# A change to a kernel

A Trainium2 kernel in Tile. Each change is traced through the code before it is run; then its result is given, and at the end why.

## The inputs

From the reference program:

~~~python
D_MODEL = 1024
BATCH = 1
SEQ = 2048
DEPTH = 1
N_HEADS = 16
HEAD_DIM = D_MODEL // N_HEADS
N_MIXERS = 2
CHUNK = 64
LEFT_CHUNKS = 8
BAND = (LEFT_CHUNKS + 1) * CHUNK
REL_CLIP = 128
N_REL = (CHUNK - 1) + REL_CLIP + 1
Q_BLOCK = 128
D_FF = int(math.ceil(D_MODEL * 8 / 3 / 256) * 256)
N_A_LAYERS = (DEPTH + N_MIXERS - 1) // N_MIXERS
RMS_EPS = 1e-6
kernel_name = "hybrid_chunkattn_stickbreak_trunk"
_drawn_inputs = setup_inputs
def setup_inputs(seed: int = 0) -> dict:
    key = jax.random.key(seed)
    ks = jax.random.split(key, 12)
    d, f = D_MODEL, D_FF
    nrm = lambda k, shape, fan: jax.random.normal(k, shape, jnp.float32) * (fan ** -0.5)
    gain = lambda k: 1.0 + 0.02 * jax.random.normal(k, (DEPTH, d), jnp.float32)
    return {
        "x": jax.random.normal(ks[0], (BATCH, SEQ, d), jnp.float32),
        "g_pre_mix": gain(ks[1]),
        "g_post_mix": gain(ks[2]),
        "w_qkv": nrm(ks[3], (DEPTH, d, 3 * d), d),
        "w_o": nrm(ks[4], (DEPTH, d, d), d),
        "rel_bias": 0.5 * jax.random.normal(ks[5], (N_A_LAYERS, N_HEADS, N_REL), jnp.float32),
        "g_pre_ffn": gain(ks[6]),
        "g_post_ffn": gain(ks[7]),
        "w_gate": nrm(ks[8], (DEPTH, d, f), d),
        "w_up": nrm(ks[9], (DEPTH, d, f), d),
        "w_down": nrm(ks[10], (DEPTH, f, d), f),
    }
def setup_inputs(seed=0):
    import zlib
    import numpy as np
    out = dict(_drawn_inputs(seed))
    spreads = {}
    factors = {'g_post_mix': 3.414, 'g_pre_ffn': 3.305, 'g_post_ffn': 4.957}
    for name, (base, spread) in spreads.items():
        noise = np.random.default_rng([zlib.crc32(name.encode()), seed]).standard_normal(out[name].shape)
        drawn = base * np.exp(spread * noise) if base else spread * noise
        out[name] = __import__('jax').numpy.asarray(drawn.astype(out[name].dtype))
    for name, factor in factors.items():
        out[name] = (out[name] * factor).astype(out[name].dtype)
    return out
~~~

## The kernel

This version passes the check below. Parts that the changes do not touch are left out, as marked.

~~~python
from collections import deque
from contextlib import ExitStack
import concourse.bass as bass
import concourse.tile as tile
from concourse import mybir
from concourse._compat import with_exitstack
from concourse.masks import make_identity
F32 = mybir.dt.float32
F32R = mybir.dt.float32r
AF = mybir.ActivationFunctionType
ALU = mybir.AluOpType
PSUM = bass.MemoryType.PSUM
DRAM = bass.MemoryType.DRAM
P = 128
D = 1024
SEQ = 2048
# ... lines 17 to 19 left out
KT = D // P
HALF = 512
GROUP = 2 * HALF
NG = SEQ // GROUP
NF = DFF // P
# ... lines 25 to 29 left out
BLOCKS = ("B11", "B21", "T1", "T2", "B22", "T3", "T4")
FACTOR = {"B11": "A11", "B21": "A12", "T1": "S1", "T2": "S2", "B22": "S4", "T3": "S3", "T4": "A22"}
BLOCK_AT = {"A11": 0, "A21": 1, "A22": 2, "A12": 3}
C512 = 0.216
# ... lines 34 to 48 left out
):
    nc = tc.nc
    pe, act, dve, pool, sp = nc.tensor, nc.scalar, nc.vector, nc.gpsimd, nc.sync
    const = ctx.enter_context(tc.tile_pool(name="const", bufs=1))
    dram = ctx.enter_context(tc.tile_pool(name="dram", bufs=1, space=DRAM))
    wp = ctx.enter_context(tc.tile_pool(name="wp", bufs=2))
    hp = ctx.enter_context(tc.tile_pool(name="hp", bufs=2))
    xp = ctx.enter_context(tc.tile_pool(name="xp", bufs=2))
    ps = ctx.enter_context(tc.tile_pool(name="ps", bufs=2, space=PSUM))
# ... lines 58 to 64 left out
    sp.dma_start(gt, gains)
    PRE_MIX, POST_MIX, PRE_FFN, POST_FFN = range(4)
    x1_d = [dram.tile([P, KT, HALF], F32, name=f"x1_{i}") for i in range(2 * NG)]
    attn_d = [[dram.tile([P, HALF], F32, name=f"attn_{p}_{i}") for p in range(NPAIR)] for i in range(2 * NG)]
    khist_d = [[dram.tile([P, 2, HALF], F32, name=f"kh_{p}_{g}") for p in range(NPAIR)] for g in range(NG - 1)]
    vhist_d = [[dram.tile([P, 4, 256], F32, name=f"vh_{j}_{g}") for j in range(NPAIR // 2)] for g in range(NG - 1)]
    y_d = [dram.tile([P, KT, HALF], F32, name=f"y_{i}") for i in range(2)]
    a_d = [{n: dram.tile([P, NF // 2, HALF], F32, name=f"a{n}_{g}") for n in BLOCKS} for g in range(NG)]
# ... lines 73 to 76 left out
    with tc.tile_pool(name="extp", bufs=1) as extp:
        ext = extp.tile([NH, EXT], F32, name="ext")
        dve.memset(ext, 0.0)
        sp.dma_start(ext[:, 64 : 64 + N_REL], rel_bias)
# ... lines 81 to 83 left out
        )
        sp.dma_start(ext_d, ext)
    plan, roomy = [], set()
    for g in range(NG):
        plan += [w_a[n] for n in range(3 * NPAIR // 2)]
        plan += [w_o[c] for c in range(4)] * 2
        if g == 0:
            roomy |= set(range(len(plan) - 6, len(plan) + 2))
    ready = []
    def w_tile(name):
        return tuple(wp.tile([P, 1024], F32R, tag=t, name=f"{t}_{name}", bufs=4) for t in ("whi", "wlo"))
    def split_part(hi, lo, raw):
        act.activation(hi, raw, AF.Copy)
        dve.tensor_tensor(lo, raw, hi.bitcast(F32), op=ALU.subtract)
    def fetch():
        n = len(ready)
        if n == len(plan):
            return
        tiles = [w_tile(f"{n}_{c}") for c in range(2)]
        raw = None
        if n in roomy:
            raw = phase["ap"].tile([P, 4 * HALF], F32, tag="q", name=f"raw_{n}", bufs=2)
            sp.dma_start(raw, plan[n])
# ... lines 107 to 121 stand in the diff
            self.tiles = tiles
        def part(self, which, k, c):
            n = (k % 4) * 256
            return self.tiles[k // 4][which][:, n + c.start : n + c.stop]
        def hi(self, k, c=slice(0, 256)):
            return self.part(0, k, c)
        def lo(self, k, c=slice(0, 256)):
            return self.part(1, k, c)
    def take(ahead=True):
        n = taken[0]
        taken[0] += 1
        if len(ready) == n:
            fetch()
        if ahead:
            fetch()
        return Slab(ready[n])
    def dense_bank(n, wide=False):
        if "psf" in phase and n % 2:
            return phase["psf"].tile([P, HALF], F32, tag="pd", name="mm", bufs=6)
        if wide and n % 2:
            return phase["psa"].tile([P, 4, P], F32, tag="tt", name="mm", bufs=2).rearrange("p a b -> p (a b)")
        return ps.tile([P, HALF], F32, tag="mm", name="mm")
    def products(pt, a_hi, a_lo, b_hi, b_lo, first, last, go_on=False):
        pe.matmul(pt, a_hi, b_hi, start=first, stop=False, skip_group_check=go_on)
        pe.matmul(pt, a_hi, b_lo, start=False, stop=False, skip_group_check=go_on)
        pe.matmul(pt, a_lo, b_hi, start=False, stop=last, skip_group_check=go_on)
    later = deque()
    credit = [0.0]
    def tick(w):
        credit[0] += w
        while later and credit[0] >= later[0][0]:
            cost, step = later.popleft()
            credit[0] -= cost
            step()
        if not later:
            credit[0] = 0.0
    def drain():
        while later:
            later.popleft()[1]()
    def pause(w):
        return [(w, lambda: None)]
    turn = [0]
    def scratch(name):
        n = turn[0] % 9
        if "fp" in phase:
            turn[0] += 1
        if "fp" in phase and n >= 4:
            return phase["fp"].tile([P, HALF], F32, tag="tmp", name=name, bufs=5)
        return xp.tile([P, 640], F32, tag="sc", name=name, bufs=4)
    def narrow(name):
        return scratch(name)[:, :HALF]
# ... lines 173 to 176 left out
    def add_square(src, total, first, eng=dve, sq=None):
        if first:
            act.activation(total, src, AF.Square)
            return
        if sq is None:
            sq = scratch("sq")[:, : src.shape[-1]]
        act.activation(sq, src, AF.Square)
        eng.tensor_tensor(total, total, sq, op=ALU.add)
    def rstd_steps(total, dst, wait=8.0, keep=None, bank=None):
        nb = total.shape[-1] // P
        bank = bank or norm_bank
        r = {}
        def by_token():
            pt = bank("pssq")
            for b in range(nb):
                pe.matmul(pt[:, 0, b : b + 1], total[:, b * P : b * P + P], ones[:, 0:1], start=True, stop=True)
            m = const.tile([P, 4], F32, tag="ms", name="ms", bufs=2)
            dve.tensor_scalar(m[:, :nb], pt[:, 0, :nb], 1.0 / D, EPS, op0=ALU.mult, op1=ALU.add)
            r[0] = const.tile([P, 4], F32, tag="rs", name="rs", bufs=2) if keep is None else keep
            pool.tensor_tensor(r[0][:, :nb], m[:, :nb], neg_half.to_broadcast([P, nb]), op=ALU.pow)
        return [(1.0, by_token)] + pause(wait) + [(1.0, lambda: spread(r[0], dst, bank))]
    def norm_bank(name):
        return ps.tile([P, 4, P], F32, tag="mm", name=name)
    def spread(r, dst, bank=norm_bank):
# ... lines 201 to 205 left out
    class Prep:
# ... lines 207 to 213 left out
        def load(self, w=1.6):
            def one(k):
                def go():
                    if k == 0:
                        self.buffer()
                    sp.dma_start(self.t[:, k, :], self.src[:, k, :])
                    add_square(self.t[:, k, :], self.total, k == 0)
                return w, go
            return [one(k) for k in range(KT)]
        def rstd(self, wait=8.0, bank=None):
            return [(0.0, lambda: later.extendleft(reversed(rstd_steps(self.total, self.r, wait, bank=bank))))]
# ... lines 225 to 243 left out
        def split(self, w=1.0, odd=None):
            def one(k):
                def go():
                    if k == 0:
                        self.ht = Cols(self.s)
                        hts[self.s] = self.ht
                    h = self.t[:, k, :]
                    split(self.ht.hi(k), self.ht.lo(k), h, odd if odd and k % 2 else dve)
                    self.done.add(k)
                return w, go
            return [one(k) for k in range(KT)]
    def split(hi, lo, src, eng=dve):
        act.activation(hi, src, AF.Copy)
        eng.tensor_tensor(lo, src, hi.bitcast(F32), op=ALU.subtract)
    def hb_tile(n, dtype=F32R, shape=(2, 4, HALF)):
        n_ht[0] += 1
        pool_ = hp if n < 4 else phase["fp"]
        return pool_.tile([P, *shape], dtype, tag=f"hb{n}", name=f"hb{n}_{n_ht[0]}", bufs=1)
    class Cols:
        def __init__(self, s):
            self.tiles = [hb_tile(2 * s), hb_tile(2 * s + 1)]
        def hi(self, k, c=slice(0, HALF)):
            return self.tiles[k // 4][:, 0, k % 4, c]
        def lo(self, k, c=slice(0, HALF)):
            return self.tiles[k // 4][:, 1, k % 4, c]
    class Post:
        def __init__(self, y, total, gain, res, dst):
            self.y, self.total, self.gain, self.res, self.dst = y, total, gain, res, dst
        def square(self, dt, src, sq=None):
# ... lines 273 to 275 left out
        def rstd(self, wait=8.0):
            return rstd_steps(self.total, self.total, wait)
        def finish(self, w, share):
            def one(dt):
                def go():
                    y, io = self.y[dt], self.res[:, dt, :]
                    dve.scalar_tensor_tensor(
                        y, y, gt[:, self.gain, dt : dt + 1], self.total, op0=ALU.mult, op1=ALU.mult
                    )
                    (dve if dt % 4 < share else pool).tensor_tensor(io, io, y, op=ALU.add)
                    if dt % 2:
                        sp.dma_start(self.dst[:, dt - 1 : dt + 1, :], self.res[:, dt - 1 : dt + 1, :])
                return w, go
            return [one(dt) for dt in range(KT)]
# ... lines 290 to 304 left out
    phase = {}
# ... lines 306 to 311 left out
        sp.dma_start(t, bass.AP(tensor=e.tensor, offset=e.offset, ap=[[1, P], [1, 640]]))
# ... lines 313 to 348 left out
    def keep_qk(g, s, p, which, t):
# ... lines 350 to 360 left out
        here = slice((s + 1) * HALF, (s + 2) * HALF)
# ... lines 362 to 372 left out
    class Attend:
# ... lines 374 to 378 left out
        def blocks(self, ib):
# ... lines 380 to 382 left out
        def scores(self, ib):
# ... lines 384 to 388 left out
            cols = slice(ib * P, ib * P + P)
# ... lines 390 to 396 left out
            for h in range(2):
                c0 = cuts[h][0]
# ... lines 399 to 402 left out
            for h in range(2):
                c0 = cuts[h][0]
# ... lines 405 to 421 left out
        def transposed(self, ib, fill):
# ... lines 423 to 425 left out
            cols = slice(ib * P, ib * P + P)
            sc = [self.sc.pop((ib, h)) for h in range(2)]
            blocks = self.blocks(ib)
            for h in range(2):
                part = blocks[:4]
# ... lines 431 to 433 left out
                dst = self.pT[:, h, 0 : len(part), cols]
# ... lines 435 to 445 left out
        def output(self):
# ... lines 447 to 450 left out
            terms = [(0, cur, 0, 0, HALF)]
# ... lines 452 to 479 left out
    def o_half(g, s, beside, at):
        while (g, s) not in ats:
            yield None
        src = ats[g, s]
# ... lines 484 to 486 left out
        tag, per, bufs = (("k", 6, 2), ("v", 2, 5))[s]
# ... lines 488 to 491 left out
        def total():
# ... lines 493 to 496 left out
        if not last:
            sums, sq = total()
            post = Post(y, sums, POST_MIX, x[i], x1_d[i])
            posts[g, s] = post
        def part(pt, dt, ks):
            c = slice((dt % 2) * P, (dt % 2) * P + P)
            for k in ks:
                products(
                    pt, w.hi(k, c), w.lo(k, c), src.hi(k), src.lo(k), k == 0, k == KT - 1
                )
                yield 3 * C512
        for d2 in range(KT // 2):
# ... lines 509 to 511 left out
            pts = {}
            for dt in (2 * d2, 2 * d2 + 1):
                if dt == at:
                    while ("pv", g, 1, NPAIR - 1) not in said:
                        yield None
                    if last and s == 0:
                        drain()
# ... lines 519 to 521 left out
                if d2 == 0 and s == 0:
                    if dt == 0:
                        for n in range(2):
                            pts[n] = ps.tile([P, HALF], F32, tag="mm", name="py")
# ... lines 526 to 546 left out
    class Blocks:
# ... lines 548 to 552 left out
        def sums(self, w):
            steps = []
            for t in range(2):
                def one(k, t=t):
                    if k == 0:
                        self.total = nrm_tile("total")
                    c = io("sum")
                    sp.dma_start(c, self.src[t][:, k, :])
                    add_square(c, self.total, k == 0)
                steps += [(w, lambda k=k, one=one: one(k)) for k in range(KT)]
                steps.append((3.0, lambda t=t: rstd_steps(self.total, None, keep=self.r[t])[0][1]()))
            return steps
# ... lines 565 to 567 left out
                row = phase["fp"].tile([P, HALF], F32, tag="tot", name="row", bufs=2)
# ... lines 569 to 576 left out
        def put(self, name, k, src):
# ... lines 578 to 580 left out
        def first(self, w):
            steps, c = [], {}
            def load(k):
                if k == 0:
                    t = xp.tile([P, 10 * HALF], F32, tag="big", name="sums", bufs=1)
                    self.wait = t.rearrange("p (k c) -> p k c", k=10)
                c[k] = [io("b11"), io("b12"), io("b22")]
                for dst, t, kk in zip(c[k], (0, 1, 1), (k, k, k + 4)):
                    self.column(dst, t, kk)
                self.column(self.wait[:, 4 + k, :], 0, k + 4)
            def sums(k):
                b11, b12, b22 = c[k]
                t3, t4 = self.wait[:, k, :], self.wait[:, 4 + k, :]
                dve.tensor_tensor(t3, b22, b12, op=ALU.subtract)
                dve.tensor_tensor(b12, b12, b11, op=ALU.subtract)
                dve.tensor_tensor(b22, b22, b12, op=ALU.subtract)
                dve.tensor_tensor(t4, t4, b22, op=ALU.subtract)
            def put(k):
                for name, src in zip(("B11", "T1", "T2"), c.pop(k)):
                    self.put(name, k, src)
            for k in range(4):
                steps += [(w, lambda k=k, f=f: f(k)) for f in (load, sums, put)]
            return steps
        def all(self, w):
            steps, c = [], {}
            def load(k):
                c[k] = [io("b11"), io("b12"), io("b22"), narrow("b21")]
                for dst, t, kk in zip(c[k], (0, 1, 1, 0), (k, k, k + 4, k + 4)):
                    self.column(dst, t, kk)
            def one(k):
                b11, b12, b22, b21 = c[k]
                for name, src in (("B11", b11), ("B22", b22), ("B21", b21)):
                    self.put(name, k, src)
            def two(k):
                b11, b12, b22, b21 = c[k]
                t3 = narrow("t3")
                dve.tensor_tensor(t3, b22, b12, op=ALU.subtract)
                dve.tensor_tensor(b12, b12, b11, op=ALU.subtract)
                self.put("T3", k, t3)
                self.put("T1", k, b12)
            def three(k):
# ... lines 622 to 624 left out
                self.put("T2", k, b22)
                self.put("T4", k, b21)
            for k in range(4):
                steps += [(w, lambda k=k, f=f: f(k)) for f in (load, one, two, three)]
            return steps
        def second(self, w):
            def one(k, name, t):
                c = io("b2")
                self.column(c, t, k + 4)
                self.put(name, k, c)
            return [(w, lambda k=k, n=n, t=t: one(k, n, t)) for n, t in (("B21", 0), ("B22", 1)) for k in range(4)]
        def third(self, w):
            return [
                (w, lambda k=k, n=n, at=at: self.put(n, k, self.wait[:, at + k, :]))
                for n, at in (("T3", 0), ("T4", 4))
                for k in range(4)
            ]
    NC = NF // 2
    def weight_sums(src, dst):
        t = {}
        def load(n):
            t[n] = phase["ap"].tile(list(src[n].shape), F32, tag="ws", name=f"ws_{n}", bufs=4)
            sp.dma_start(t[n], src[n])
        def add(out_, a, b, op):
            dve.tensor_tensor(t[out_], t[a], t[b], op=op)
        sums = (
# ... lines 651 to 658 stand in the diff
    def gate_up_sums(c):
        return weight_sums({n: w_gu[c, BLOCK_AT[n]] for n in BLOCK_AT}, {n: sum_gu[n][:, c, :] for n in sum_gu})
    def down_sums(c):
        def at(t):
            return t[:, c, :] if c == 0 else t[:, c : c + 2, :].rearrange("p a b -> p (a b)")
        return weight_sums({n: at(w_d[BLOCK_AT[n]]) for n in BLOCK_AT}, {n: at(sum_d[n]) for n in sum_d})
    stream, loaded, made, used = [], [], [], [0]
    def ffn_ahead(u):
        while len(loaded) < len(stream) and len(loaded) <= u + stream[len(loaded)][2]:
            loaded.append(stream[len(loaded)][0]())
        while len(made) < len(loaded) and len(made) <= u + stream[len(made)][3]:
            made.append(stream[len(made)][1](loaded[len(made)]))
    def ffn_take():
        ffn_ahead(used[0])
        used[0] += 1
        return made[used[0] - 1]
    def gate_up_stream(c, n):
        a = FACTOR[n]
        def load():
            raw = phase["fp"].tile([P, 1024], F32, tag="w4", name="raw4", bufs=4)
            sp.dma_start(raw, w_gu[c, BLOCK_AT[a]] if a in BLOCK_AT else sum_gu[a][:, c, :])
            return raw
        def make(raw):
            w = w_tile(f"gu{c}_{n}")
# ... lines 683 to 716 stand in the diff
        big = xp.tile([P, 10, HALF], F32, tag="big", name="terms", bufs=1)
        def product(pts, name, first, after):
            hi, lo = ffn_take()
            for i in range(2):
                for k in range(4):
                    c = slice(i * HALF + k * P, i * HALF + k * P + P)
                    products(
                        pts[i], hi[:, c], lo[:, c], b.t[name][:, 0, k, :], b.t[name][:, 1, k, :],
                        first and k == 0, k == 3, not first,
                    )
                    yield 3 * C512
                after(i)
        def finish(gate, up):
            dve.tensor_tensor(gate, gate, up, op=ALU.mult)
        for c in range(NC):
            p1, p5, u2 = ([big[:, 3 * n + c % 2, :], big[:, 3 * n + 2, :]] for n in range(3))
            t = {}
            def copy(pts, dst):
                return lambda i: act.activation(dst[i], pts[i], AF.Copy)
            def put(n):
                sp.dma_start(a_d[g][n][:, c, :], t[n])
            def c11(i):
                if i == 0:
                    t["B11"] = narrow("b11")
                    act.activation(t["B11"], pa[0], AF.Silu)
                else:
                    finish(t["B11"], pa[1])
                    put("B11")
            def u(i):
                dve.tensor_tensor(u2[i], pb[i], p1[i], op=ALU.add)
                dve.tensor_tensor(p5[i], p5[i], p1[i], op=ALU.add)
            def closing(pts, terms, then):
                def go(i):
                    dve.tensor_tensor(terms[i], pts[i], terms[i], op=ALU.add)
                    if i == 0:
                        act.activation(terms[0], terms[0], AF.Silu)
                    else:
                        finish(*terms)
                        then(terms[0])
                return go
            def sub(n, a, b_, to=None):
                t[n] = narrow(n) if to is None else to
                dve.tensor_tensor(t[n], a, b_, op=ALU.subtract)
            def c12(x_):
                t["B12"] = x_
                sub("T1", x_, t["B11"])
                put("T1")
            def c22(x_):
                t["B22"] = x_
                put("B22")
                sub("T3", x_, t["B12"], t["B12"])
                put("T3")
                sub("T2", x_, t["T1"])
                put("T2")
            def c21(x_):
                t["B21"] = x_
                put("B21")
                sub("T4", x_, t["T2"])
                put("T4")
            pa = [bank("pa") for _ in range(2)]
            yield from product(pa, "B11", True, copy(pa, p1))
            yield from product(pa, "B21", False, c11)
            pc = [bank("pc") for _ in range(2)]
            yield from product(pc, "T1", True, copy(pc, p5))
            pb = [bank("pb") for _ in range(2)]
            yield from product(pb, "T2", True, u)
            yield from product(pc, "B22", False, closing(pc, u2, c12))
# ... lines 784 to 854 stand in the diff
        def sums(self, w):
            def one(dt):
                if dt == 0:
                    self.total = nrm_tile("total")
                c = io("y")
                sp.dma_start(c, self.y[:, dt, :])
                add_square(c, self.total, dt == 0)
            return [(w, lambda dt=dt: one(dt)) for dt in range(KT)]
        def rstd(self, wait):
            return [(0.0, lambda: later.extendleft(reversed(rstd_steps(self.total, self.total, wait))))]
        def write(self, w):
            def one(dt):
                y, res = io("y"), io("res")
                sp.dma_start(y, self.y[:, dt, :])
                sp.dma_start(res, self.res[:, dt, :])
                dve.scalar_tensor_tensor(
                    y, y, gt[:, self.gain, dt : dt + 1], self.total, op0=ALU.mult, op1=ALU.mult
                )
                dve.tensor_tensor(y, res, y, op=ALU.add)
                sp.dma_start(self.dst[:, dt, :], y)
            return [(w, lambda dt=dt: one(dt)) for dt in range(KT)]
    def begin(weights):
        ap = phase["ap"]
        a, b = heads
        u = Cols(0)
        stage = hb_tile(2, F32, (KT, HALF))
        raw = hb_tile(3, F32, (KT * HALF,))
        for n in range(2):
            ready.append([w_tile(f"{n}_{c}") for c in range(2)])
# ... lines 884 to 886 left out
        for k in range(KT):
            if k % 2 == 0:
                s = slice(k * 256, k * 256 + 512)
                sp.dma_start(raw[:, s], plan[0][:, s])
                to = ready[0][k // 4]
                part = slice(k % 4 * 256, k % 4 * 256 + 512)
                split_part(to[0][:, part], to[1][:, part], raw[:, s])
            h = stage[:, k, :]
            sp.dma_start(h, x[0][:, k, :])
            act.activation(u.hi(k), h, AF.Copy, scale=g_[:, k : k + 1])
            dve.scalar_tensor_tensor(
                u.lo(k), h, g_[:, k : k + 1], u.hi(k).bitcast(F32), op0=ALU.mult, op1=ALU.subtract
            )
        total = xp.tile([P, HALF], F32, tag="io", name="total_0", bufs=3)
        for k in range(KT):
            add_square(stage[:, k, :], total, k == 0, pool)
        for c in range(2):
            s = slice(c * 1024, c * 1024 + 1024)
            part = raw[:, 2048 + c * 1024 : 3072 + c * 1024]
            sp.dma_start(part, plan[1][:, s])
            split_part(*ready[1][c], part)
        for k in range(KT):
            sp.dma_start(second.t[:, k, :], x[1][:, k, :])
# ... lines 910 to 913 left out
        pts = []
        for which in range(2):
            pt = ps.tile([P, HALF], F32, tag="mm", name="pqk")
            c = slice(which * P, which * P + P)
            for k in range(KT):
                products(pt, qw.hi(k, c), qw.lo(k, c), u.hi(k), u.lo(k), k == 0, k == KT - 1)
                yield 3 * C512
            pts.append(pt)
        def bank(name):
            return phase["psa"].tile([P, 4, P], F32, tag="po", name=name, bufs=1)
        def square(k):
            return 0.4, lambda: add_square(second.t[:, k, :], second.total, k == 0)
        later.extend(pause(1.5) + rstd_steps(total, rstd, 4.0, keep=r, bank=bank))
        later.extend([square(k) for k in range(KT)] + second.rstd(4.0, bank))
        both = zip(second.norm(), second.split(odd=pool))
        later.extend((0.2, step) for pair in both for _, step in pair)
        v = ap.tile([P, 4, 256], F32, tag="v", name="v_0", bufs=5)
        for t2 in range(2):
            pt = phase["psa"].tile([P, 2, 256], F32, tag="tt", name="pv_", bufs=2)
            for n in range(2):
                c = slice((2 * t2 + n) * P, (2 * t2 + n) * P + P)
                for k in range(KT):
                    products(pt[:, n, :], u.hi(k, c), u.lo(k, c), vw.hi(k), vw.lo(k), k == 0, k == KT - 1)
                    yield 3 * C256
            for n in range(2):
                m = 2 * t2 + n
                act.activation(v[:, m, :], pt[:, n, :], AF.Copy, scale=r[:, m : m + 1])
        vs[0, 0, 0] = v
        ts = []
        for which in range(2):
            t = xp.tile([P, HALF], F32, tag="io", name="t", bufs=3)
            dve.scalar_tensor_tensor(t, pts[which], (0.125, 1.0)[which], rstd, op0=ALU.mult, op1=ALU.mult)
            ts.append(t)
        drain()
        for which in range(2):
            keep_qk(0, 0, 0, which, ts[which])
        weights.extend((qw, vw))
        again = Prep(0, x[0], PRE_MIX)
        again.r = rstd
        later.extend(again.load_only() + again.norm() + again.split())
    def dense():
        halves = [slice(0, HALF), slice(HALF, GROUP)]
        for g in range(NG):
            for p in range(NPAIR):
                if p > 0:
                    qw = take()
                else:
                    if g == 0:
                        weights = []
                        yield from begin(weights)
                        qw, vw = weights
                    else:
                        qw, vw = take(ahead=False), take(ahead=False)
                        last = posts[g - 1, 1]
                        sp1 = preps[1].split()
                        near = last.rstd()
                        later.extend(sp1[:4] + near[:1] + sp1[4:] + near[2:] + last.write(0.7))
                        yield from qk_job(g, 0, 0, qw)
                        drain()
                        yield from v_job(g, 0, 0, vw)
                    said.add(("qk", g, 0, 0))
                    if g > 0:
                        said.add(("start", g))
                    yield from qk_job(g, 1, 0, qw)
                    said.add(("qk", g, 1, 0))
                    fetch()
                    yield from v_job(g, 1, 0, vw)
                    if g == 0:
# ... lines 982 to 994 stand in the diff
                if p % 2 == 0:
                    vw = take()
                    for s in range(2):
                        yield from v_job(g, s, p // 2, vw)
            n = 2 * (g + 1)
            if g == NG - 1:
                yield from o_half(g, 0, blocks[0].spreads() + pause(1.0) + blocks[0].first(2.5), 4)
                drain()
                yield from o_half(g, 1, blocks[0].second(3.0), 0)
                drain()
                break
            preps = [Prep(s, x[n + s], PRE_MIX) for s in range(2)]
            yield from o_half(
                g, 0, preps[0].load(w=1.5) + pause(3.0) + preps[0].rstd() + pause(1.0) + preps[0].norm(), 4
            )
            drain()
            load, write = preps[1].load(w=2.0), posts[g, 0].write(2.0)
            yield from o_half(
                g, 1,
                preps[0].split(1.2) + load[:3] + posts[g, 0].rstd() + load[3:] + write[:5] + preps[1].rstd()
                + write[5:] + preps[1].norm(),
                0,
            )
            drain()
        for step in blocks[0].third(0.0):
            step[1]()
        for g in range(NG):
            i = 2 * g
            if g == 0:
                later.extend(pause(56.0))
                for t in range(2):
                    late = Late(y_d[t], POST_MIX, x[2 + t], x1_d[2 + t])
                    later.extend(late.sums(6.0) + late.rstd(6.0) + late.write(10.0))
                later.extend(blocks[1].sums(8.0) + blocks[1].spreads())
            else:
                for late in halves:
                    later.extend(late.sums(6.0) + late.rstd(6.0) + late.write(10.0))
            yield from gate_up(g, blocks[g])
            drain()
# ... lines 1034 to 1040 stand in the diff
                yield from down(g, spill)
                drain()
                continue
            N = HALF // 2
            y = [hb_tile(4 + t, F32, (KT, HALF)) for t in range(2)]
            res = [hb_tile((6, 0)[t], F32, (KT, HALF)) for t in range(2)]
            total = []
# ... lines 1048 to 1072 stand in the diff
        phase["fp"] = stack_f.enter_context(tc.tile_pool(name="fp", bufs=2))
        phase["psf"] = stack_f.enter_context(tc.tile_pool(name="psf", bufs=2, space=PSUM))
    said = set()
    posts = {}
# ... lines 1077 to 1087 stand in the diff
    def fill(t):
        owed[0] += t
        while owed[0] > 0:
            c = next(work)
            if c is None:
                owed[0] = 0.0
                return
            spent[0] += c
            owed[0] -= c
            tick(c / (3 * C512))
    def until(key):
        while key not in said:
            c = next(work)
            assert c is not None, key
            spent[0] += c
            owed[0] -= c
            tick(c / (3 * C512))
    for g in range(NG):
        until(("start", g))
        spent[0] = owed[0] = 0.0
        jobs = [Attend(g, i % 2, i // 2) for i in range(2 * NPAIR)]
        due, total = [], 0.0
        for p in range(NPAIR):
# ... lines 1111 to 1114 left out
            for kind, s in seq:
                total += QK_COST if kind == "qk" else V_COST
                i = 2 * p + s
                due.append((4 * i - 1.4 if kind == "qk" else 4 * i + 4, total))
# ... lines 1119 to 1141 left out
    for c in work:
        tick(c / (3 * C512))
    drain()
    stack_f.close()
_INS = ["x", "gains", "w_a", "w_o", "rel_bias", "w_gu", "w_d"]
def _layout(inputs):
    import numpy as np
    a = {k: np.asarray(v) for k, v in inputs.items()}
    def rows(w):
        return np.transpose(w.reshape(-1, P, w.shape[1]), (1, 0, 2))
# ... lines 1152 to 1173 left out
def kernel(**inputs):
# ... lines 1175 to 1180 left out
    for name in _INS:
        v = np.ascontiguousarray(laid[name])
        arrays[f"in_{name}"] = v
        args.append(nc.dram_tensor(f"in_{name}", v.shape, mybir.dt.from_np(v.dtype), kind="ExternalInput").ap())
# ... lines 1185 to 1190 left out
~~~

## The check

Each version is built for the chip and then run in the instruction-level simulator with its race detector on. The run must end, and the outputs must be finite and agree with the reference within bounds. A version can fail by a data race, a semaphore race, a deadlock, NaN or inf, wrong values, a read of memory that it has not written, or a refusal by the build. The simulator fills memory that was never written with NaN and refuses most reads of bytes that still belong to an earlier tile. Tile gives a tile its slot at its first write; tiles of one tag take their slots in the order in which the code first writes them, while other ready work may be reordered; a deadlock over slots is found when the kernel is built.

## Change 1, to the kernel above

~~~diff
--- before.py
+++ after.py
@@ -107,15 +107,21 @@
         for c in range(2):
             here = slice(c * 1024, c * 1024 + 1024)
             if n in roomy:
-                part = raw[:, here]
+                part, ins = raw[:, here], None
             else:
                 if "fp" in phase:
                     part = phase["fp"].tile([P, 1024], F32, tag="w4", name=f"raw_{n}_{c}", bufs=4)
                 else:
                     part = wp.tile([P, 1024], F32, tag="raw", name=f"raw_{n}_{c}", bufs=1)
-                sp.dma_start(part, plan[n][:, here])
+                ins = sp.dma_start(part, plan[n][:, here])
             split_part(*tiles[c], part)
         ready.append(tiles)
+        if units and n in UNIT_AT:
+            with tc.issue_after(ins.ins):
+                for _, step in units.popleft():
+                    step()
+    UNIT_AT = set(range(2, 12)) | set(range(22, 32))
+    units = deque()
     taken = [0]
     class Slab:
         def __init__(self, tiles):
@@ -651,8 +657,8 @@
             ("A22", "A21", "A22", ALU.add), ("A21", "A11", "A21", ALU.subtract),
             ("A11", "A22", "A11", ALU.subtract), ("A12", "A12", "A11", ALU.subtract),
         )
-        steps = [(0.5, lambda n=n: load(n)) for n in ("A11", "A21", "A22", "A12")] + pause(6.0)
-        steps += [(2.0, lambda a=a: add(*a)) for a in sums] + pause(4.0)
+        steps = [(0.5, lambda n=n: load(n)) for n in ("A11", "A21", "A22", "A12")]
+        steps += [(2.0, lambda a=a: add(*a)) for a in sums]
         for n, at in (("S1", "A22"), ("S3", "A21"), ("S2", "A11"), ("S4", "A12")):
             steps.append((0.5, lambda n=n, at=at: sp.dma_start(dst[n], t[at])))
         return steps
@@ -683,34 +689,22 @@
             split_part(*w, raw)
             return w
         return load, make, 4, 3
-    odd = [0]
-    def down_stream(g, n, cs, c0, cols):
+    def down_stream(g, n, c):
         a = FACTOR[n]
-        m = len(cs) * HALF
         def load():
-            odd[0] += 1
-            if odd[0] % 2:
-                raw = phase["fp"].tile([P, 1024], F32, tag="rawx", name="raw_x", bufs=1)
-            else:
-                raw = wp.tile([P, 1024], F32, tag="raw", name="raw_d", bufs=1)
+            raw, cols = narrow("raw_d"), narrow("raw_a")
             src = w_d[BLOCK_AT[a]] if a in BLOCK_AT else sum_d[a]
-            sp.dma_start(raw[:, :m], src[:, cs[0] : cs[0] + len(cs), :].rearrange("p a b -> p (a b)"))
-            cols_ = []
-            for c in cs:
-                cols_.append(narrow("raw_a")[:, :cols])
-                sp.dma_start(cols_[-1], a_d[g][n][:, c, c0 : c0 + cols])
-            return raw, cols_
+            sp.dma_start(raw, src[:, c, :])
+            sp.dma_start(cols, a_d[g][n][:, c, :])
+            return raw, cols
         def make(got):
-            raw, cols_ = got
-            w = w_tile(f"d{g}_{n}_{cs[0]}_{c0}")
-            split_part(w[0][:, :m], w[1][:, :m], raw[:, :m])
-            acts = []
-            for r in cols_:
-                t = phase["fp"].tile([P, 2, HALF], F32R, tag="w4", name="a", bufs=4)
-                split(t[:, 0, :cols], t[:, 1, :cols], r)
-                acts.append(t)
-            return w, acts
-        return load, make, 2, 1
+            raw, cols = got
+            hi, lo = (t[:, :HALF] for t in w_tile(f"d{g}_{n}_{c}"))
+            split_part(hi, lo, raw)
+            t = phase["fp"].tile([P, 2, HALF], F32R, tag="w4", name="a", bufs=4)
+            split(t[:, 0, :], t[:, 1, :], cols)
+            return hi, lo, t
+        return load, make, 4, 3
     def bank(name):
         return phase["psf"].tile([P, HALF], F32, tag="pd", name=name, bufs=6)
     def gate_up(g, b):
@@ -784,71 +778,86 @@
             yield from product(pb, "T3", False, closing(pb, p5, c22))
             yield from product(pb, "T4", False, closing(pb, p1, c21))
     def down_order(g):
-        chunks = [[0]] + [[c, c + 1] for c in range(1, NC, 2)]
-        for n in ("B11", "T1", "B21", "B22", "T2", "T3", "T4"):
-            parts = ((0, HALF),) if n != "T4" or g < NG - 1 else ((0, HALF // 2), (HALF // 2, HALF // 2))
-            for c0, cols in parts:
-                for cs in chunks:
-                    yield n, cs, c0, cols
+        return ("B11", "T1", "B21", "B22", "T2", "T3", "T4") if g < NG - 1 else (
+            "B11", "T1", "T2", "T3", "B22", "B21", "T4")
     def down(g, store, between=lambda n: None):
+        end = g == NG - 1
         p = xp.tile([P, 10, HALF], F32, tag="big", name="terms", bufs=1)
         p1, p5 = ([p[:, 4 * n + d, :] for d in range(4)] for n in range(2))
-        def four(late):
+        whole = slice(0, HALF)
+        def four(late=False):
             return [
                 bank("pd") if d < 2 or not late else ps.tile([P, HALF], F32, tag="mm", name="pd")
                 for d in range(4)
             ]
-        def product(pts, first, after):
-            for m in range(len(range(0, NC, 2))):
-                (hi, lo), acts = ffn_take()
+        def product(pts, first, after, parts=(whole,), tail=2):
+            def part(item, m, d, here):
+                hi, lo, a = item
+                w = slice(d * P, d * P + P)
+                products(
+                    pts[d][:, here], hi[:, w], lo[:, w], a[:, 0, here], a[:, 1, here],
+                    first and m == 0, m >= NC - tail - 1, not first or m >= NC - tail,
+                )
+                return 3 * C512 * (here.stop - here.start) / HALF
+            for m in range(NC - tail):
+                item = ffn_take()
                 for d in range(4):
-                    for n, a in enumerate(acts):
-                        cols = pts[d].shape[-1]
-                        w = slice(n * HALF + d * P, n * HALF + d * P + P)
-                        products(
-                            pts[d], hi[:, w], lo[:, w], a[:, 0, :cols], a[:, 1, :cols],
-                            first and m == 0, m == NC // 2 and n == len(acts) - 1, not first,
-                        )
-                        yield 3 * C512 * cols / HALF
-                    if m == NC // 2:
-                        after(d)
+                    yield part(item, m, d, whole)
+            items = []
+            for here in parts:
+                for d in range(4):
+                    for m in range(tail):
+                        if len(items) == m:
+                            items.append(ffn_take())
+                        yield part(items[m], NC - tail + m, d, here)
+                    after(d, here)
+                between_parts(here)
+        def between_parts(here):
+            if here.start or here.stop < HALF:
+                between(1 if here.start == 0 else 2)
         def copy(pts, to):
-            return lambda d: act.activation(to[d], pts[d], AF.Copy)
+            return lambda d, _: act.activation(to[d], pts[d], AF.Copy)
         def add(a, b_):
             return lambda dst: dve.tensor_tensor(dst, a, b_, op=ALU.add)
-        pa = four(False)
+        pa, pb = four(), four(True)
         yield from product(pa, True, copy(pa, p1))
-        pb = four(True)
         yield from product(pb, True, copy(pb, p5))
-        yield from product(
-            pa, False, lambda d: store(0, d, 0, HALF, lambda dst: act.activation(dst, pa[d], AF.Copy))
-        )
-        yield from product(pb, False, lambda d: None)
-        pc = four(False)
         u2 = {}
-        def u(d):
-            u2[d] = narrow("u2")
+        if end:
+            terms = hb_tile(1, F32, (KT, HALF))
+            u2 = {d: terms[:, d, :] for d in range(4)}
+            u3 = {d: terms[:, 4 + d, :] for d in range(4)}
+        else:
+            u3 = p1
+            yield from product(
+                pa, False, lambda d, _: store(0, d, whole, lambda dst: act.activation(dst, pa[d], AF.Copy))
+            )
+            yield from product(pb, False, lambda d, _: None)
+        pc = four()
+        def u(d, _):
+            if not end:
+                u2[d] = narrow("u2")
             dve.tensor_tensor(u2[d], pc[d], p1[d], op=ALU.add)
         yield from product(pc, True, u)
-        for d in range(4):
-            store(1, d, 0, HALF, add(pb[d], u2[d]))
-        def c22(d):
-            dve.tensor_tensor(p1[d], pc[d], p1[d], op=ALU.add)
-            store(1, 4 + d, 0, HALF, add(p1[d], p5[d]))
+        def c12(d, _):
+            store(1, d, whole, add(pb[d], u2[d]))
+        if not end:
+            for d in range(4):
+                c12(d, 0)
+        def c22(d, _):
+            dve.tensor_tensor(u3[d], pc[d], p1[d], op=ALU.add)
+            store(1, 4 + d, whole, add(u3[d], p5[d]))
         yield from product(pc, False, c22)
-        between(0)
-        if g < NG - 1:
-            pe_ = four(True)
-            yield from product(pe_, True, lambda d: store(0, 4 + d, 0, HALF, add(pe_[d], p1[d])))
-            return
-        for part in range(2):
-            c0, cols = part * HALF // 2, HALF // 2
-            pe_ = [b[:, :cols] for b in four(part == 0)]
-            yield from product(
-                pe_, True,
-                lambda d: store(0, 4 + d, c0, cols, add(pe_[d], p1[d][:, c0 : c0 + cols])),
-            )
-            between(1 + part)
+        if end:
+            yield from product(pb, False, c12)
+            between(0)
+            p2 = four()
+            yield from product(p2, True, lambda d, _: store(0, d, whole, add(p2[d], p1[d])))
+        p4 = four(not end)
+        yield from product(
+            p4, True, lambda d, here: store(0, 4 + d, here, add(p4[d][:, here], u3[d][:, here])),
+            (slice(0, HALF // 2), slice(HALF // 2, HALF)) if end else (whole,), 4 if end else 2,
+        )
     class Late:
         def __init__(self, y, gain, res, dst):
             self.y, self.gain, self.res, self.dst = y, gain, res, dst
@@ -982,13 +991,8 @@
                         drain()
                         said.add(("start", g))
                     continue
-                if g == 0 and p == 1:
-                    for c in range(NC):
-                        later.extend(gate_up_sums(c))
                 if g == NG - 1 and p == 2:
-                    later.extend(blocks[0].sums(5.0))
-                    for c in [0] + list(range(1, NC, 2)):
-                        later.extend(down_sums(c))
+                    later.extend(blocks[0].sums(8.0))
                 for s in range(2):
                     yield from qk_job(g, s, p, qw)
                     said.add(("qk", g, s, p))
@@ -1034,7 +1038,7 @@
             if g == 0:
                 halves = [Late(y_d[t], POST_FFN, x1_d[i + t], out[i + t]) for t in range(2)]
                 later.extend(blocks[1].all(12.0))
-                def spill(t, dt, c0, cols, put):
+                def spill(t, dt, here, put):
                     dst = narrow("y")
                     put(dst)
                     sp.dma_start(y_d[t][:, dt, :], dst)
@@ -1048,25 +1052,18 @@
             for t in range(2):
                 sp.dma_start(res[t], x1_d[i + t])
                 total.append(phase["fp"].tile([P, HALF], F32, tag="tot", name="total", bufs=2))
-            def keep(t, dt, c0, cols, put):
-                here = slice(c0, c0 + cols)
+            def keep(t, dt, here, put):
                 put(y[t][:, dt, here])
                 add_square(y[t][:, dt, here], total[t][:, here], dt == 0)
             def post_of(t, here):
                 return Post([y[t][:, dt, here] for dt in range(KT)], total[t][:, here], POST_FFN,
                             res[t][:, :, here], out[i + t][:, :, here])
             def ended(n):
-                if n == 0:
-                    post = post_of(1, slice(0, HALF))
-                    free = lambda name: bank(name).rearrange("p (b t) -> p b t", b=4)
-                    later.extend(
-                        pause(6.0) + rstd_steps(post.total, post.total, 6.0, bank=free) + post.finish(2.0, 4)
-                    )
-                    return
-                drain()
-                post = post_of(0, slice(n * N - N, n * N))
-                later.extend(pause(2.0 if n == 1 else 0.0) + rstd_steps(post.total, post.total, 4.0))
-                later.extend(post.finish(3.0, 4) if n == 1 else post.finish(0.0, 2))
+                post = post_of(*((1, slice(0, HALF)), (0, slice(0, N)), (0, slice(N, HALF)))[n])
+                wait, w, share = ((4.0, 2.0, 2), (1.0, 0.5, 3), (0.0, 0.0, 2))[n]
+                if n:
+                    drain()
+                later.extend(pause(wait) + rstd_steps(post.total, post.total, 5.0) + post.finish(w, share))
             yield from down(g, keep, ended)
             drain()
     def open_ffn():
@@ -1077,11 +1074,13 @@
     blocks = [Blocks(g) for g in range(NG)]
     for g in range(NG):
         stream.extend(gate_up_stream(c, n) for c in range(NC) for n in BLOCKS)
-        stream.extend(down_stream(g, n, cs, c0, cols) for n, cs, c0, cols in down_order(g))
+        stream.extend(down_stream(g, n, c) for n in down_order(g) for c in range(NC))
     stack_a, stack_f = ExitStack(), ExitStack()
     ctx.enter_context(tc.manual_schedule(engines={mybir.EngineType.PE}))
     phase["ap"] = stack_a.enter_context(tc.tile_pool(name="ap", bufs=2))
     phase["psa"] = stack_a.enter_context(tc.tile_pool(name="psa", bufs=2, space=PSUM))
+    units.extend(gate_up_sums(c) for c in range(NC))
+    units.extend(down_sums(c) for c in [0] + list(range(1, NC, 2)))
     work = dense()
     spent = [0.0]
     owed = [0.0]
~~~

### Trace

1. The diff, in order.
- `fetch`: keeps the DMA in `ins`; for `n in UNIT_AT` it issues a unit of weight sums under `tc.issue_after(ins.ins)`. Tag `ws`, DRAM `sum_gu`, `sum_d`.
- `weight_sums`: two pauses go.
- `down_stream`: one chunk per item; raw data and activations come from `narrow` (tags `sc`, `tmp`); weights in `whi`/`wlo`, activations in `w4`; look-ahead becomes 4 and 3.
- `down_order`, `down`: a separate order for the last group; banks `pd`, `mm`; a tail of 2 or 4 chunks; `hb1` for `u2`, `u3`.
- `dense`: the sums leave `later`; `blocks[0].sums(8.0)`.
- `spill`, `keep`, `ended`: a slice `here` replaces `c0, cols`.
- Stream construction and `units.extend`.

2. Can `ins` be None where `ins.ins` is read? Each group adds 12 + 8 = 20 plan entries. After the first group `roomy` is range(14, 22). `UNIT_AT` is 2..11 and 22..31, disjoint from that, so `ins` is the DMA of c = 1. `begin` fills `ready` with entries 0 and 1, so `fetch` starts at 2. No None arrives.

3. Are all units issued before they are read? DFF is 2816, NF 22, NC 11. There are 11 gate/up units and 1 + 5 = 6 down units, 17 in all, against 20 places in `UNIT_AT`. Entries 22..26 carry units 11..16 and belong to group 1's `w_a`, still in the attention phase that owns `phase["ap"]`. The sums in DRAM are therefore traced before the stream loads them. Within one unit the loads precede the adds and the adds precede the stores; the next unit's `ws` tiles wait only for earlier adds and stores. The NoSync edges point back to an already traced DMA, so no cycle forms here.

4. Do the stream and the consumer agree in `down`? For g = 0 the order is B11, T1, B21, B22, T2, T3, T4, and the calls are pa, pb, pa, pb, pc, pc, p4: seven. For the last group the stream is B11, T1, T2, T3, B22, B21, T4, and the calls are pa, pb, pc, pc, pb, p2, p4. B22 lands on the bank holding T1; B21 starts a new bank and `add(p2[d], p1[d])` adds B11 from `p1`, which `c22` leaves alone because it writes `u3`. T4 is added to `u3`. The algebra matches.

5. Can the tail lock the weight slots? `w_tile` has 4 slots per tag. With tail 2, taking base + 1 makes base + 4, whose slot is that of base, still read by d = 1..3. Those matmuls need only base and base + 1, both already made, and banks already open, so base is released without base + 4. ACT's copies may be scheduled ahead of the waiting split. With tail 4, used only for T4 of the last group, base + 3 is the last item of the stream (7 + 4 = 11), so nothing asks for a fifth slot. No circular wait is seen.

6. Scratch: before the makes in one `ffn_ahead`, items u+3 and u+4 are loaded and not yet split, four tiles of the nine that `scratch` rotates through. In `down(0)` the `u2` tiles add four, each consumed by `c12` directly after the T2 product. No holder depends on a later tile of its own tag in the printed lines.

7. Accumulation flags: the first chunk has start, at m = 0 over the whole bank. The tail uses start=False, also on half slices, so it adds to columns already written. The Trainium skill's PSUM page says a matmul without `first_mm` adds where the bit is set, and that `last_mm` has no observable effect on hardware, so on the chip the early `stop` does no harm.

8. PSUM slots in the last group: pa takes 4 `pd`, pb takes 2 `pd` and 2 `mm`; pc takes the two free `pd` and pa's first ones after their copies. p2 reuses further `pd` slots and p4 waits for those already read. `ended(0)` issues norm work on `mm` only after `c12` has read pb. This closes.

9. `hb_tile(1, F32, (KT, HALF))` is 8 × 512 × 4 = 16 KiB, equal to the default 2 × 4 × 512 × 4. The last group's other tiles are 4, 5, 6 and 0. The lines assigning Blocks tiles are left out; nothing printed shows hb1 live here.

10. In what order does the last group call `store`, and does `keep` stand that order? `keep` does `add_square(y[t][:, dt, here], total[t][:, here], dt == 0)`. In `add_square`, only `first` writes `total` without reading it: `act.activation(total, src, AF.Square)`. Otherwise it runs `eng.tensor_tensor(total, total, sq, op=ALU.add)`.
For t = 1 in the old code, `store(1, d, ...)` for d = 0..3 came before `c22`'s `store(1, 4 + d, ...)`, so dt = 0 was first. In the new last group, `if not end:` skips the early `c12` loop. The fourth product runs `c22`, and its `store(1, 4 + d, whole, add(u3[d], p5[d]))` runs with dt = 4, 5, 6, 7. Only the fifth product, `product(pb, False, c12)`, reaches dt = 0.

11. Who writes `total[1]` before dt = 4? It is made by `phase["fp"].tile([P, HALF], F32, tag="tot", name="total", bufs=2)`, with no memset printed between that and `down`. The only printed writers are `add_square`, and later `rstd_steps` in `ended(0)`. So the first access to `total[1]` is `tensor_tensor(total, total, sq)` at dt = 4, reading bytes that this tile never received. The slot holds either nothing or an older `row` tile of tag `tot`. The data dependencies follow trace order, so no schedule puts dt = 0's Square ahead of it.
Were the read let through, dt = 0 would then overwrite the sum and lose dt 4..7, giving a wrong norm for that half. The read is met first.

12. For t = 0, B21 stores dt 0..3 before T4 stores 4..7, per column half, so that total is started properly. In `down(0)`, `spill` does not accumulate.

13. Weighing: the unstarted `total[1]` at dt = 4 of the last group is certain on every schedule. It is an uninitialised or stale read, ahead of any NaN or wrong output that follows from it. Slot deadlocks in the new tail were examined and not found, though unseen lines leave some room. The forecast is a failure by a read of memory never written or still another tile's.

Verdict before the run: it reads memory that it has not written, or goes out of bounds (chance of passing: 4 in 100).

### Result

The version read memory that it had not written, or went out of bounds.

~~~text
RuntimeError: Attempt to read data for sbuf tensor total_19960 (id: 2686) accessed memory that's potentially conflicting with
  - row_14245 (line 574, id: 1828)
~~~

## Trying a fix

Steps 10 and 11 found this fault. `total_19960` is `total[1]` in `dense`, read by `add_square` at dt = 4 before any write; `row_14245`, id 1828 from line 574, is the earlier tag `tot` tile whose bytes it meets. The repair tried here starts each sum at its first stored dt.

~~~diff
--- before.py
+++ after.py
@@ -1055,5 +1055,5 @@
             def keep(t, dt, here, put):
                 put(y[t][:, dt, here])
-                add_square(y[t][:, dt, here], total[t][:, here], dt == 0)
+                add_square(y[t][:, dt, here], total[t][:, here], dt == 4 * t)
             def post_of(t, here):
                 return Post([y[t][:, dt, here] for dt in range(KT)], total[t][:, here], POST_FFN,
~~~

In the last group t = 1 is stored as dt 4..7, then 0..3, and t = 0 as dt 0..3, then 4..7. With `dt == 4 * t` each total starts once and gathers eight squares; for t = 0 the start covers the whole width. `keep` serves only this group, so nothing else moves. Both totals still fit two `tot` slots. The remaining risk is a later fault in the split tail or `ended`, which the failed run may never have reached. Chance of passing: 88 in 100.

The patched version passed the check.

The run confirms that starting t = 1 at dt = 4 removes the stale read, and no second fault shows in the simulator; the patched version was not run on a chip. The patch cures the fault and keeps the whole change. It ties `keep` to the present store order, so a later reorder could break it again. A `memset` of both totals with no starting call would be another place to mend.

## Why change 1 failed

The deciding rule comes from the code: in `add_square` only the call with `first` overwrites the total, so that call must be the earliest store for each t. The passing kernel has the same `dt == 0` line; there `store(1, d, ...)` for d = 0 to 3 preceded `c22`. In the changed order, had the read been let through, the Square at dt = 0 would have overwritten what dt 4 to 7 had added, leaving 512 of 1024 features under `1.0 / D`. A chip would compute that wrong norm too (not run).

The trace in hindsight. Steps 10 and 11 decided it, with the right cause. Step 3 is false in "Entries 22..26 carry units 11..16": entries 2..11 take units 0..9, so 22..28 carry units 10..16, still within group 1's `w_a` entries 20..31. Step 8 is false in "pc takes the two free `pd`": pa's four and pb's two fill all six, so pc waits for pa's four. Step 6 is too strong in "No holder depends on a later tile of its own tag": in `gate_up` each `T1` tile is released only after `sub("T2", x_, t["T1"])`, which writes a tile drawn later from the same rotation, and the two can both be `tmp` tiles. Step 11's second consequence, the loss of dt 4..7, is cured by the same patch. Change 1 was built and reached the simulator, which had already settled the doubts over slots in steps 5 and 6. Step 9 rested on left-out lines for the lifetime of `hb1`.

To carry over. When a change reorders the stores that feed a running sum, check that the call which begins the sum, here chosen by `dt == 0`, is still the first one for each total.
